# A change to a kernel

A Trainium2 kernel in Tile for eight cores. Each change is traced through the code before it is run; then its result is given, and at the end why.

## The inputs

From the reference program:

~~~python
D_MODEL = 1024
BATCH = 1
SEQ = 512
DEPTH = 1
D_MIX = D_MODEL
D_CONV = D_MIX // 2
D_ATTN = D_MIX - D_CONV
CONV_WIDTH = 3
CONV_GROUPS = 8
HEAD_DIM = 64
V_DIM = 2 * HEAD_DIM
N_HEADS = D_ATTN // V_DIM
Q_WIDTH = N_HEADS * 2 * HEAD_DIM
D_IN = 3 * D_CONV + 2 * Q_WIDTH + N_HEADS * V_DIM
Q_BLOCK = 128
N_EXPERT_GROUPS = 4
EXPERTS_PER_GROUP = 8
TOP_K = 2
D_EXPERT = D_MODEL // 2
EPS = 1e-6
kernel_name = "hymba_conv_diffattn_hmoe_layer"
_drawn_inputs = setup_float32
def setup_float32(seed: int = 0) -> dict:
    key = jax.random.key(0)
    ks = jax.random.split(key, 20)
    f32 = jnp.float32
    G, E, F = N_EXPERT_GROUPS, EXPERTS_PER_GROUP, D_EXPERT
    def nrm(k, shape, scale):
        return jax.random.normal(k, shape, f32) * scale
    return {
        "x": nrm(ks[0], (BATCH, SEQ, D_MODEL), 1.0),
        "attn_norm_g": 1.0 + nrm(ks[1], (DEPTH, D_MODEL), 0.02),
        "w_in": nrm(ks[2], (DEPTH, D_MODEL, D_IN), D_MODEL ** -0.5),
        "conv_w": nrm(ks[3], (DEPTH, CONV_WIDTH, D_CONV), CONV_WIDTH ** -0.5),
        "conv_out_g": 1.0 + nrm(ks[4], (DEPTH, D_CONV), 0.02),
        "q_norm_g": 1.0 + nrm(ks[5], (DEPTH, HEAD_DIM), 0.02),
        "k_norm_g": 1.0 + nrm(ks[6], (DEPTH, HEAD_DIM), 0.02),
        "lambda_q1": nrm(ks[7], (DEPTH, HEAD_DIM), 0.1),
        "lambda_k1": nrm(ks[8], (DEPTH, HEAD_DIM), 0.1),
        "lambda_q2": nrm(ks[9], (DEPTH, HEAD_DIM), 0.1),
        "lambda_k2": nrm(ks[10], (DEPTH, HEAD_DIM), 0.1),
        "attn_subln_g": 1.0 + nrm(ks[11], (DEPTH, V_DIM), 0.02),
        "w_out": nrm(ks[12], (DEPTH, D_MIX, D_MODEL), D_MIX ** -0.5),
        "ffn_norm_g": 1.0 + nrm(ks[13], (DEPTH, D_MODEL), 0.02),
        "w_router_group": nrm(ks[14], (DEPTH, D_MODEL, G), D_MODEL ** -0.5),
        "w_router_expert": nrm(ks[15], (DEPTH, D_MODEL, G * E), D_MODEL ** -0.5),
        "w_exp_gate": nrm(ks[16], (DEPTH, G, E, D_MODEL, F), D_MODEL ** -0.5),
        "w_exp_up": nrm(ks[17], (DEPTH, G, E, D_MODEL, F), D_MODEL ** -0.5),
        "w_exp_down": nrm(ks[18], (DEPTH, G, E, F, D_MODEL), F ** -0.5),
    }
def setup_float32(seed=0):
    import zlib
    import numpy as np
    out = dict(_drawn_inputs(seed))
    spreads = {}
    factors = {'conv_out_g': 9.578,
     'q_norm_g': 2.965,
     'k_norm_g': 3.057,
     'lambda_q2': 4.067,
     'lambda_k2': 6.71,
     'attn_subln_g': 11.789,
     'lambda_q1': 8.0,
     'lambda_k1': 8.0,
     'ffn_norm_g': 5.679}
    for name, (base, spread) in spreads.items():
        noise = np.random.default_rng([zlib.crc32(name.encode()), seed]).standard_normal(out[name].shape)
        drawn = base * np.exp(spread * noise) if base else spread * noise
        out[name] = __import__('jax').numpy.asarray(drawn.astype(out[name].dtype))
    for name, factor in factors.items():
        out[name] = (out[name] * factor).astype(out[name].dtype)
    return out
def setup_inputs():
    return {k: jnp.asarray(v).astype(jnp.bfloat16) for k, v in setup_float32(0).items()}
~~~

## The kernel

This version passes the check below.

~~~python
import numpy as np
import ml_dtypes
import concourse.bass as bass
from concourse.replica_groups import get_cc_xor_peer_info
from concourse import mybir
F32 = mybir.dt.float32
BF = mybir.dt.bfloat16
AF = mybir.ActivationFunctionType
OP = mybir.AluOpType
AX = mybir.AxisListType
G = [list(range(8))]
EPS = 1e-6
CAP = 64
ORD = [0, 2, 1, 3]
def input_shard_spec():
    e = (None, ("core_a", "core_b"), "hbm", None, None)
    return {"w_exp_gate": e, "w_exp_up": e, "w_exp_down": e}
def _consts():
    c = np.zeros((128, 864), np.float32)
    i = np.arange(128)
    c[:, 0:128] = np.eye(128)
    c[:, 128:256] = (i[:, None] < i[None, :])
    c[:, 256:384] = 1.0
    c[:, 384:512] = (i[:, None] % 64 == i[None, :] % 64)
    c[:, 512:576] = np.arange(64)[None, :]
    for h in range(2):
        for t in range(64):
            c[64 * h + t, 576 + 128 * h + 32 * (t // 16) + t % 16] = 1.0
    c[i, 832 + i % 16] = 1.0
    return c.astype(ml_dtypes.bfloat16)
def _thr():
    t = np.zeros((8, 128, 2), np.float32)
    for p in range(8):
        t[p, :, 0] = 0
        t[p, :, 1] = 1000 if p % 2 else -1000
    return t
def kernel(tc, ins, outs):
    nc = tc.nc
    V, A, PE, PO, SP = nc.vector, nc.scalar, nc.tensor, nc.gpsimd, nc.sync
    out = outs[0]
    x = ins["x"][0]
    w_in = ins["w_in"][0]
    w_out = ins["w_out"][0]
    wg = ins["w_exp_gate"][0, 0]
    wu = ins["w_exp_up"][0, 0]
    wd = ins["w_exp_down"][0, 0]
    ctab = nc.inline_tensor(_consts(), name="ctab")
    ttab = nc.inline_tensor(_thr(), name="ttab")
    pid = SP.partition_id()
    head = pid // 2
    vb = V.partition_id() % 2
    pp_ = PO.partition_id()
    pb = PE.partition_id() % 2
    from contextlib import ExitStack
    ET = mybir.EngineType
    with ExitStack() as es:
        P = es.enter_context(tc.sbuf_pool(name="main", bufs=1))
        ew = es.enter_context(tc.sbuf_pool(name="ew", bufs=1))
        att_cm = tc.sbuf_pool(name="att", bufs=1)
        S = att_cm.__enter__()
        es.enter_context(tc.manual_schedule(engines={ET.PE, ET.DVE, ET.Activation, ET.SP}))
        A.preload_act_table_set("natural_log_exp_and_others")
        z = P.tile([128, 512], BF, name="z")
        PO.memset(z[:], 0.0)
        xs = S.tile([128, 4, 1024], BF, name="xs")
        W = S.tile([128, 8, 576], BF, name="W")
        wv = w_in.rearrange("(k p) c -> p k c", p=128)
        idt = P.tile([128, 128], BF, name="idt")
        va = S.tile([8, 128], BF, name="va")
        A.dma_start(out=idt[:], in_=ctab[:, 0:128])
        A.dma_start(out=va[:], in_=ins["attn_norm_g"][0].rearrange("(k p) -> k p", p=128))
        for t in range(4):
            SP.dma_start(out=xs[:, t, :], in_=x[t * 128:(t + 1) * 128, :])
        for kk in range(0, 8, 4):
            for j in range(3):
                SP.dma_start(out=W[:, kk:kk + 4, 128 * j:128 * j + 128], in_=wv[:, kk:kk + 4, bass.ds(1536 + 512 * j + head * 128, 128)])
        cst = P.tile([128, 736], BF, name="cst")
        woC = P.tile([128, 4, 1024], BF, name="woC")
        def ldC(c):
            SP.dma_start(out=woC[:, c, :], in_=w_out[0:512, :].rearrange("(r c q) d -> c r q d", c=4, q=16)[c])
        woA = P.tile([128, 4, 1024], BF, name="woA")
        def ldA(i):
            SP.dma_start(out=woA[:, 2 * i:2 * i + 2], in_=w_out[512 + 256 * i:768 + 256 * i, :].rearrange("(h p) d -> p h d", p=128))
        vb_ = S.tile([10, 128], BF, name="vb_")
        vec2 = S.tile([4, 2, 64], BF, name="vec2")
        thr = P.tile([128, 2], F32, name="thr")
        def ldS(i):
            if i == 0:
                SP.dma_start(out=vb_[0:8, :], in_=ins["ffn_norm_g"][0].rearrange("(k p) -> k p", p=128))
            elif i < 3:
                SP.dma_start(out=vb_[7 + i:8 + i, :].rearrange("p (j d) -> p j d", j=2), in_=ins[("q_norm_g", "k_norm_g")[i - 1]][0:1, :].unsqueeze(1).broadcast_to((1, 2, 64)))
            elif i == 3:
                SP.dma_start(out=vec2[0:3], in_=ins["conv_w"][0, :, bass.ds(pid * 64, 64)].unsqueeze(1).broadcast_to((3, 2, 64)))
            elif i == 4:
                SP.dma_start(out=vec2[3:4], in_=ins["conv_out_g"][:, bass.ds(pid * 64, 64)].unsqueeze(1).broadcast_to((1, 2, 64)))
            else:
                SP.dma_start(out=thr[:], in_=ttab[bass.ds(pid, 1)].rearrange("o p c -> (o p) c"))
        for j in range(3):
            SP.dma_start(out=W[:, :, 384 + 64 * j:448 + 64 * j], in_=wv[:, :, bass.ds(512 * j + pid * 64, 64)])
            ldS(j)
        lq = S.tile([128, 4, 64], BF, name="lq")
        def ldL(j):
            n = ["lambda_q1", "lambda_k1", "lambda_q2", "lambda_k2"][j]
            SP.dma_start(out=lq[:, j, :], in_=ins[n][0:1, :].broadcast_to((128, 64)))
        for j in range(4):
            ldC(j)
            if j < 3:
                ldS(3 + j)
        ldL(0)
        ldA(0)
        for j in range(1, 4):
            ldL(j)
        gs = P.tile([128, 128], BF, name="gs")
        SP.dma_start(out=gs[:], in_=ins["attn_subln_g"][0:1, :].broadcast_to((128, 128)))
        SP.dma_start(out=cst[:], in_=ctab[:, 128:864])
        xo = P.tile([128, 512], BF, name="xo")
        xov = x.rearrange("(j i s q) d -> s i j q d", j=2, i=2, s=8)
        wrs = [P.tile([128, 4, 2 * n], BF, name="wr%d" % n) for n in (4, 32)]
        wrg = P.tile([128, 4, 2], BF, name="wrg")
        def ldx(h, i):
            PO.dma_start(out=xo[64 * h + 32 * i:64 * h + 32 * i + 32, :], in_=xov[bass.ds(pp_, 1), i, :, :, 512 * h:512 * h + 512].rearrange("o j q d -> (o j) q d"))
        WG = ew.tile([128, 4, 8, 512], BF, name="WG")
        WU = ew.tile([128, 4, 8, 512], BF, name="WU")
        Wg = [WG[:, e] for e in range(4)]
        Wu = [WU[:, e] for e in range(4)]
        def ldw(i, lo=0, hi=8):
            e = i // 2
            t_, s_ = ((Wg, wg), (Wu, wu))[i % 2]
            while lo < hi:
                n = min(4, hi - lo)
                SP.dma_start(out=t_[e][:, lo:lo + n, :], in_=s_[e].rearrange("(k p) f -> p k f", p=128)[:, lo:lo + n, :])
                lo += n
        ldw(0, 0, 4)
        def gate(i, src, k=0):
            e = i // 2
            PO.tensor_copy((Wg, Wu)[i % 2][e][0:1, k, 0:1], src)
        identb = idt[:]
        ut = cst[:, 0:128]
        onesb = cst[:, 128:256]
        identf = P.tile([128, 128], F32, name="identf")
        PO.tensor_copy(identf[:], idt[:])
        o64 = S.tile([128, 128], F32, name="o64")
        PO.memset(o64[:], 0.0)
        PO.memset(o64[0:64, 0:64], 1.0 / 64)
        PO.memset(o64[64:128, 64:128], 1.0 / 64)
        epst = P.tile([128, 1], F32, name="epst")
        PO.memset(epst[:], EPS)
        uT = S.tile([128, 258], F32, name="uT")
        PO.memset(uT[0:64, 0:2], 0.0)
        kq = S.tile([128, 128], F32, name="kq")
        PO.iota(kq[:], pattern=[[1, 128]], base=0, channel_multiplier=-1, allow_small_or_imprecise_dtypes=True)
        mask = S.tile([128, 512], F32, name="mask")
        PO.memset(mask[:, 0:256], 0.0)
        ff = P.tile([128, 128], F32, name="ff")
        iof = P.tile([128, 64, 8], BF, name="iof")
        def rstd(dst, src, scale, n=128):
            A.activation(dst, src, AF.Ln, bias=epst[0:n, :], scale=scale)
            A.activation(dst, dst, AF.Exp, scale=-0.5)
        kO = S.tile([128, 256], F32, name="kO")
        vO = S.tile([128, 256], F32, name="vO")
        kP = P.tile([128, 256], F32, name="kP")
        vP = P.tile([128, 256], F32, name="vP")
        rA = P.tile([128, 2, 8, 32], BF, name="rA")
        rC = P.tile([128, 4, 128], BF, name="rC")
        mA = P.tile([128, 2, 8, 2, 16], BF, name="mA")
        mC = P.tile([64, 8, 2, 4, 16], BF, name="mC")
        gf = P.tile([128, 10], F32, name="gf")
        gwr = P.tile([128, 4, 2, 36], F32, name="gwr")
        ps_cm = tc.psum_pool(name="ps1", bufs=1)
        Q = ps_cm.__enter__()
        if True:
            def bank(tag, bufs=1, dt=F32, n=512):
                return Q.tile([128, n], dt, name=tag, tag=tag, bufs=bufs)
            def warm(n, dst):
                for i in range(n):
                    PE.matmul(dst, z[:, 0:128], z[:], start=True, stop=True)
            dum = bank("sps", bufs=2)
            warm(4, dum[:])
            PE.matmul(dum[:], z[:, bass.ds(pb * 128, 128)], z[:], start=True, stop=True)
            vp = Q.tile([128, 8], BF, name="vp", tag="tp", bufs=2)
            PE.transpose(vp[:], va[:], idt[0:8, 0:8])
            gT = S.tile([128, 8], F32, name="gT")
            V.tensor_copy(gT[:], vp[:])
            sx = S.tile([128, 4], F32, name="sx")
            junk = S.tile([128, 1024], BF, name="junk")
            xT = S.tile([128, 8, 512], BF, name="xT")
            xh = S.tile([128, 8, 512], BF, name="xh")
            xl = S.tile([128, 8, 512], BF, name="xl")
            for t in range(4):
                tp = Q.tile([128, 8, 128], BF, name="tp", tag="tp", bufs=2) if t < 2 else Q.tile([128, 8, 128], BF, name="tp", tag=("cps", "bps")[t - 2], bufs=1)
                for k in range(8):
                    PE.transpose(tp[:, k, :], xs[:, t, 128 * k:128 * k + 128], identb)
                if t == 1:
                    A.copy(xT[:, :, 128 * t:128 * t + 128], tp[:])
                else:
                    V.tensor_copy(xT[:, :, 128 * t:128 * t + 128], tp[:])
            for k in range(8):
                if k % 3 == 2:
                    A.activation(xh[:, k, :], xT[:, k, :], AF.Identity, scale=gT[:, k:k + 1])
                else:
                    V.tensor_scalar(xh[:, k, :], xT[:, k, :], gT[:, k:k + 1], None, op0=OP.mult)
            for t in range(4):
                A.activation(junk[:], xs[:, t, :], AF.Square, scale=1.0 / 32, accum_out=sx[:, t:t + 1])
            rx = S.tile([128, 4], F32, name="rx")
            rstd(rx[:], sx[:], 1.0)
            for k in range(8):
                V.scalar_tensor_tensor(xl[:, k, :], xT[:, k, :], gT[:, k:k + 1], xh[:, k, :], op0=OP.mult, op1=OP.subtract)
            ex = S.tile([128, 4], F32, name="ex")
            V.tensor_scalar(ex[:], sx[:], EPS, EPS, op0=OP.add, op1=OP.mult)
            exq = S.tile([128, 2, 1], F32, name="exq")
            V.tensor_copy(exq[:], ex[:].rearrange("p (t b) -> p t b", b=2)[:, :, bass.ds(vb, 1)])
            rxq = S.tile([128, 2, 1], F32, name="rxq")
            V.tensor_copy(rxq[:], rx[:].rearrange("p (t b) -> p t b", b=2)[:, :, bass.ds(vb, 1)])
            rx2 = S.tile([128, 4], F32, name="rx2")
            V.tensor_tensor(rx2[:], rx[:], rx[:], OP.mult)
            qkv = [bank("qkv0"), bank("qkv1")]
            def projq(xx, first, last, ks=range(8)):
                for k in ks:
                    for t in range(2):
                        PE.matmul(qkv[t][:, 0:384], xx[:, k, bass.ds(pb * 128 + 256 * t, 128)], W[:, k, 0:384], start=(first and k == 0), stop=(last and k == 7))
            cps = bank("cps")
            bps = bank("bps")
            cdst = (cps[:, 0:256], bps[:, 0:256], cps[:, 256:512])
            def convp(j, xx, first, last):
                c0 = 384 + 64 * j
                for k in range(8):
                    for h in range(2):
                        PE.matmul(cdst[j][64 * h:64 * h + 64, :], W[:, k, c0:c0 + 64], xx[:, k, 256 * h:256 * h + 256],
                                  start=(first and k == 0), stop=(last and k == 7), skip_group_check=True)
            projq(xh, True, False)
            projq(xl, False, True, range(6))
            vp2 = Q.tile([128, 10], BF, name="vp2", tag="tp", bufs=2)
            PE.transpose(vp2[:], vb_[:], idt[0:10, 0:10])
            V.tensor_copy(gf[:], vp2[:])
            vp3 = Q.tile([128, 4], BF, name="vp3", tag="tp", bufs=2)
            PE.transpose(vp3[:], vec2[:].rearrange("p j d -> p (j d)"), idt[0:4, 0:4])
            vT2 = S.tile([128, 4], F32, name="vT2")
            V.tensor_copy(vT2[:], vp3[:])
            gqk = S.tile([128, 1], F32, name="gqk")
            V.scalar_tensor_tensor(gqk[:], gf[:, 8:9], 0.125, gf[:, 9:10], op0=OP.mult, op1=OP.mult)
            projq(xl, False, True, range(6, 8))
            convp(0, xh, True, False)
            convp(0, xl, False, True)
            lp = S.tile([128, 2, 64], F32, name="lp")
            lqv = lq[:].rearrange("p (j i) d -> p i j d", i=2)
            bm = S.tile([128, 2, 4, 64], F32, name="bm")
            PO.tensor_copy(bm[:, 0], rx2[:].unsqueeze(2).broadcast_to((128, 4, 64)))
            PO.tensor_copy(bm[:, 1], ex[:].unsqueeze(2).broadcast_to((128, 4, 64)))
            for j in range(2):
                PO.tensor_scalar(mask[:, 256 + 128 * j:384 + 128 * j], kq[:], thr[:, j:j + 1], -1e30, op0=OP.is_gt, op1=OP.mult)
            PO.tensor_tensor(lp[:], lqv[:, 0], lqv[:, 1], OP.mult)
            g8 = S.tile([128, 128], F32, name="g8")
            PO.tensor_scalar(g8[:], gs[:], 0.8, None, op0=OP.mult)
            sq = S.tile([128, 2, 256], F32, name="sq")
            ss = S.tile([128, 2, 4], F32, name="ss")
            kn = S.tile([128, 2, 256], F32, name="kn")
            for t in range(2):
                A.activation(sq[:, t], qkv[t][:, 0:256], AF.Square, scale=0.125)
                V.tensor_reduce(ss[:, t], sq[:, t].rearrange("p (c d) -> p c d", c=4), AX.X, OP.add)
            for t in range(2):
                A.activation(ss[:, t], ss[:, t], AF.Ln, bias=exq[:, t])
            A.activation(ss[:], ss[:], AF.Exp, scale=-0.5)
            for t in range(2):
                V.tensor_scalar(vO[:, 128 * t:128 * t + 128], qkv[t][:, 256:384], rxq[:, t], None, op0=OP.mult)
            def normed(c0):
                for t in range(2):
                    V.tensor_tensor(kn[:, t, 64 * c0:64 * c0 + 128].rearrange("p (c d) -> p c d", d=64), qkv[t][:, 64 * c0:64 * c0 + 128].rearrange("p (c d) -> p c d", d=64),
                                    ss[:, t, c0:c0 + 2].unsqueeze(2).broadcast_to((128, 2, 64)), OP.mult)
            normed(2)
            normed(0)
            V.tensor_copy(woA[0:1, 2, 0:1], kn[0:1, 1, 127:128])
            tk = Q.tile([128, 256], F32, name="tpk", tag="tp", bufs=2)
            for t in range(2):
                PE.transpose(tk[:, 128 * t:128 * t + 128], kn[:, t, 128:256], identf[:])
            u0 = S.tile([128, 256], F32, name="u0")
            A.copy(u0[:], cps[:, 0:256])
            A.activation(kO[:], tk[:], AF.Identity, scale=gqk[:])
            tq = Q.tile([128, 256], F32, name="tpq", tag="tp", bufs=2)
            for t in range(2):
                PE.transpose(tq[:, 128 * t:128 * t + 128], kn[:, t, 0:128], identf[:])
            qT = S.tile([128, 256], F32, name="qT")
            V.tensor_copy(qT[:], tq[:])
            c1_cm = tc.collective(replica_groups=G, shared_outs=[kP[:], vP[:], rC[:], rA[:]], sems=4)
            cc = c1_cm.__enter__()
            for arm in tc.SwitchCoreId([ET.Pool], n=128):
                pi = get_cc_xor_peer_info(arm.logical, 1, node_id_4=arm.node_id_4)
                for d_, s_, sm in ((kP, kO, cc.sems[0]), (vP, vO, cc.sems[1])):
                    cc.remote_dma(d_[:], s_[:], remote_sem=sm, pid=pi.peer_pid, routing_id=pi.peer_routing_id, dma_engine_mask=pi.peer_dma_mask)
                assert pi.peer_dma_mask == 0xFFFF
            cc.wait_inc(cc.sems[0], 16, acquire=[kP[:]])
            cc.wait_inc(cc.sems[1], 16, acquire=[vP[:]])
            ldA(1)
            SP.dma_start(out=wrg[:], in_=ins["ffn_norm_g"][0].rearrange("(j p k) -> p j k", j=4, k=2))
            for w, n in zip(wrs, ("group", "expert")):
                SP.dma_start(out=w[:], in_=ins["w_router_" + n][0].rearrange("(j p k) c -> p j (k c)", j=4, k=2))
            for i in range(3):
                ldw(i, 4 * (i == 0))
            ldw(3, 0, 2)
            ls = S.tile([128, 2], F32, name="ls")
            V.tensor_reduce(ls[:], lp[:], AX.X, OP.add)
            A.activation(ls[:], ls[:], AF.Exp)
            nlam = S.tile([128, 1], F32, name="nlam")
            V.scalar_tensor_tensor(nlam[:], ls[:, 1:2], -0.2, ls[:, 0:1], op0=OP.add, op1=OP.subtract)
            PO.tensor_copy(ff[:], cst[:, 256:384])
            iofi = PO.tensor_copy(iof[:], cst[:, 384:448].unsqueeze(2).broadcast_to((128, 64, 8)))
            with tc.issue_after(iofi.ins):
                for h in range(2):
                    for i in range(2):
                            ldx(h, i)
            for w, o, n in zip(wrs, (0, 4), (4, 32)):
                PO.tensor_tensor(gwr[:, :, :, o:o + n], w[:].rearrange("p j (k c) -> p j k c", k=2), wrg[:].unsqueeze(3).broadcast_to((128, 4, 2, n)), OP.mult)
            ps_ = S.tile([128, 2, 768], F32, name="p_")
            nm = S.tile([128, 4], F32, name="nm")
            l = S.tile([128, 4], F32, name="l")
            offs = [(0, 256), (256, 512)]
            sps = {}
            def score(t, c, who):
                if who == 0:
                    sps[t, c] = bank("sps", bufs=2) if t == 0 else bank("tp", bufs=2)
                for b in range(t + 1):
                    PE.matmul(sps[t, c][:, 256 * b + 128 * who:256 * b + 128 * who + 128], qT[64 * c:64 * c + 64, 128 * t:128 * t + 128],
                              (kO, kP)[who][64 * c:64 * c + 64, 128 * b:128 * b + 128], start=True, stop=True, skip_group_check=True)
            def smax(t, c):
                o, n = offs[t]
                j = 2 * t + c
                V.tensor_tensor_reduce(ps_[:, c, o:o + n], sps[t, c][:, 0:n], mask[:, 512 - n:512], scale=-1.0, scalar=3e38, op0=OP.add, op1=OP.min, accum_out=nm[:, j:j + 1])
                A.activation(ps_[:, c, o:o + n], ps_[:, c, o:o + n], AF.Exp, bias=nm[:, j:j + 1], scale=-1.0, accum_out=l[:, j:j + 1])
            el = S.tile([128, 2], F32, name="el")
            def mkdg(t):
                rl = S.tile([128, 1], F32, name="rl%d" % t)
                V.reciprocal(rl[:], l[:, 2 * t + 1:2 * t + 2])
                V.scalar_tensor_tensor(rl[:], rl[:], nlam[:], l[:, 2 * t:2 * t + 1], op0=OP.mult, op1=OP.mult)
                o, n = offs[t]
                V.scalar_tensor_tensor(ps_[:, 0, o:o + n], ps_[:, 1, o:o + n], rl[:], ps_[:, 0, o:o + n], op0=OP.mult, op1=OP.add)
                V.scalar_tensor_tensor(el[:, t:t + 1], l[:, 2 * t:2 * t + 1], EPS, l[:, 2 * t:2 * t + 1], op0=OP.mult, op1=OP.mult)
            rb = bps[:, 256:512]
            for h in range(2):
                for t in range(2):
                    PE.matmul(rb[64 * h:64 * h + 64, 128 * t:128 * t + 128], bm[:, 0, 2 * h + t, :], identf[:], start=True, stop=True, skip_group_check=True)
            V.tensor_tensor(u0[:], u0[:], rb, OP.mult)
            for t in range(2):
                for c in range(2):
                    score(t, c, 0)
            for t in range(2):
                for c in range(2):
                    score(t, c, 1)
            convp(2, xh, True, False)
            convp(2, xl, False, True)
            convp(1, xh, True, False)
            convp(1, xl, False, True)
            smax(0, 0)
            smax(0, 1)
            smax(1, 0)
            smax(1, 1)
            mkdg(0)
            V.tensor_tensor(uT[:, 2:258], u0[:], cps[:, 256:512], OP.mult)
            V.tensor_copy(uT[64:128, 0:2], uT[0:64, 256:258])
            y = S.tile([128, 256], F32, name="y")
            A.activation(y[:], uT[:, 2:258], AF.Identity, scale=vT2[:, 2:3])
            mkdg(1)
            V.scalar_tensor_tensor(y[:], uT[:, 1:257], vT2[:, 1:2], y[:], op0=OP.mult, op1=OP.add)
            V.scalar_tensor_tensor(y[:], uT[:, 0:256], vT2[:, 0:1], y[:], op0=OP.mult, op1=OP.add)
            V.tensor_tensor(y[:], y[:], bps[:, 0:256], OP.mult)
            ysq = S.tile([128, 256], F32, name="ysq")
            pts = {}
            def amat(t):
                o, n = offs[t]
                pt = bank("sps", bufs=2)
                for kb in range(n // 128):
                    PE.transpose(pt[:, 128 * kb:128 * kb + 128], ps_[:, 0, o + 128 * kb:o + 128 * kb + 128], identf[:])
                pts[t] = pt
            on, ops = {}, {}
            def pv(t):
                n = offs[t][1]
                op = bank("tp", bufs=2)
                for kb in range(n // 128):
                    PE.matmul(op[:, 0:128], pT[t][:, 128 * kb:128 * kb + 128], (vO, vP)[kb % 2][:, 128 * (kb // 2):128 * (kb // 2) + 128], start=(kb == 0), stop=(kb == n // 128 - 1))
                ops[t] = op
            def subln(t):
                so = S.tile([128, 1], F32, name="so%d" % t)
                jo = S.tile([128, 128], F32, name="jo%d" % t)
                A.activation(jo[:], ops[t][:, 0:128], AF.Square, accum_out=so[:])
                A.activation(so[:], so[:], AF.Ln, bias=el[:, t:t + 1], scale=1.0 / 128)
                A.activation(so[:], so[:], AF.Exp, scale=-0.5)
                on[t] = S.tile([128, 128], F32, name="on%d" % t)
                V.scalar_tensor_tensor(on[t][:], ops[t][:, 0:128], so[:], g8[:], op0=OP.mult, op1=OP.mult)
            def tpo(t):
                oT = bank("sps", bufs=2)
                PE.transpose(oT[:, 0:128], on[t][:], identf[:])
                oTv = oT[:, 0:128].rearrange("p (s q) -> p s q", q=16)
                A.copy(mA[:, 0, :, t, :], oTv)
                V.tensor_tensor(mA[:, 1, :, t, :], oTv, mA[:, 0, :, t, :], OP.subtract)
            ms = bank("qkv0")
            pT = [S.tile([128, 256], F32, name="pT0"), S.tile([128, 512], F32, name="pT1")]
            def convms():
                PE.matmul(ms[:, 0:256], o64[:], ysq[:], start=False, stop=True, skip_group_check=True)
            ry = S.tile([128, 256], F32, name="ry")
            amat(0)
            A.copy(pT[0][:], pts[0][:, 0:256])
            amat(1)
            pv(0)
            A.copy(pT[1][:, 0:256], pts[1][:, 0:256])
            A.copy(pT[1][:, 256:512], pts[1][:, 256:512])
            A.activation(ysq[:], y[:], AF.Square)
            for h in range(2):
                for t in range(2):
                    PE.matmul(ms[64 * h:64 * h + 64, 128 * t:128 * t + 128], bm[:, 1, 2 * h + t, :], identf[:], start=(t == 0), stop=False, skip_group_check=True)
            pv(1)
            convms()
            subln(0)
            subln(1)
            A.activation(ry[:], ms[:, 0:256], AF.Ln)
            A.activation(ry[:], ry[:], AF.Exp, scale=-0.5)
            V.scalar_tensor_tensor(y[:], y[:], vT2[:, 3:4], ry[:], op0=OP.mult, op1=OP.mult)
            tpo(0)
            tpo(1)
            def mv(h, j):
                return mC[:, :, j].rearrange("p s (b t) q -> p t b s q", t=2)[:, h]
            yv = [y[64 * h:64 * h + 64, :].rearrange("p (b s q) -> p b s q", b=2, s=8) for h in range(2)]
            for h in range(2):
                A.copy(mv(h, 0), yv[h])
                V.tensor_tensor(mv(h, 1), yv[h], mv(h, 0), OP.subtract)
            warm(7, bank("qkv1")[:])
            gate(3, mA[0:1, 0, 7, 1, 15:16], 2)
            ldw(3, 2, 4)
            gate(3, mC[0:1, 7, 0, 3, 15:16], 4)
            ldw(3, 4, 8)
            ldw(4, 0, 7)
            s1, s2 = cc.sems[2:4]
            i2 = cc.remote_dma_broadcast_einops(rA[:], mA[:].rearrange("p l s t q -> p l s (t q)"), remote_sem=s2, rearrange="R p l S f -> S p l R f")
            i1 = cc.remote_dma_broadcast_einops(rC[:], mC[:].rearrange("p s l a q -> p s (l a q)"), remote_sem=s1, rearrange="R (c q) S f -> S (R q) c f", sizes={"q": 16})
            cc.wait_inc(s2, i2, acquire=[rA[:]])
            cc.wait_inc(s1, i1, acquire=[rC[:]])
            c1_cm.__exit__(None, None, None)
        att_cm.__exit__(None, None, None)
        ed = es.enter_context(tc.sbuf_pool(name="ed", bufs=1, reuse_waits="tile"))
        WD = ed.tile([128, 4, 4, 1024], BF, name="WD")
        Wd = [WD[:, e] for e in range(4)]
        hown = P.tile([128, 512], F32, name="hown")
        hb = P.tile([128, 512], BF, name="hb")
        hl_ = P.tile([128, 512], BF, name="hl_")
        ev = [P.tile([128, 4, 512], BF, name="ev%d" % h) for h in range(2)]
        cmb = P.tile([64, 8, 5], F32, name="cmb")
        cb = P.tile([128, 4, 5], F32, name="cb")
        with tc.sbuf_pool(name="own", bufs=1, reuse_waits="tile") as S:
            hp = [bank("cps"), bank("qkv1")]
            def hmm(c, lh, w, first=False, last=False):
                for h in range(2):
                    PE.matmul(hp[c][64 * h:64 * h + 64, 0:256], lh, w[:, 512 * h + 256 * c:512 * h + 256 * c + 256], start=first, stop=last, skip_group_check=True)
            for hd in range(4):
                for hl in range(2):
                    for c in range(2):
                        hmm(c, rA[:, hl, 2 * hd:2 * hd + 2].rearrange("p b f -> p (b f)"), woA[:, hd, :], first=(hd == 0 and hl == 0))
            for c in range(2):
                for r in range(4):
                    for hl in range(2):
                        hmm(c, rC[:, r, 64 * hl:64 * hl + 64], woC[:, r, :], last=(r == 3 and hl == 1))
            hTs = [S.tile([128, 2, 128], F32, name="hTs%d" % c) for c in range(2)]
            lg = bank("bps")[0:64, 0:36]
            jh = S.tile([128, 512], F32, name="jh")
            sh = S.tile([128, 1], F32, name="sh")
            hTp = []
            for c in range(2):
                cs = slice(256 * c, 256 * c + 256)
                V.tensor_tensor(hown[:, cs], hp[c][:, 0:256], xo[:, cs], OP.add)
                A.copy(hb[:, cs], hown[:, cs])
                hT = bank("tp", bufs=2)
                for k in range(2):
                    PE.transpose(hT[:, 128 * k:128 * k + 128], hown[:, cs].rearrange("p (n k) -> p k n", k=2)[:, k], identf[:])
                hTp.append(hT)
            for c in range(2):
                (V.tensor_copy, A.copy)[c](hTs[c][:].rearrange("p k f -> p (k f)"), hTp[c][:, 0:256])
            A.activation(jh[:], hown[:], AF.Square, scale=1.0 / 32, accum_out=sh[:])
            gate(4, hb[0:1, 511:512], 7)
            ldw(4, 7, 8)
            ldw(6, 0, 1)
            PO.tensor_tensor(hl_[:], hown[:], hb[:], OP.subtract)
            fs = bank("qkv0")[:, 0:1]
            rh = S.tile([128, 1], F32, name="rh")
            for c in range(2):
                for k in range(2):
                    for h in range(2):
                        PE.matmul(lg, hTs[c][:, k, 64 * h:64 * h + 64], gwr[:, 2 * h + c, k, :], start=(c == 0 and k == 0 and h == 0), stop=(c == 1 and k == 1 and h == 1))
            PE.matmul(fs, ff[:], sh[:], start=True, stop=True)
            rstd(rh[:], fs, 1.0)
            gm = S.tile([64, 1], F32, name="gm")
            V.tensor_reduce(gm[:], lg[:, 0:4], AX.X, OP.max)
            pen = S.tile([64, 4], F32, name="pen")
            V.tensor_scalar(pen[:], lg[:, 0:4], gm[:], -1e30, op0=OP.is_lt, op1=OP.mult)
            M = S.tile([64, 32], F32, name="M")
            V.tensor_tensor(M[:].rearrange("p (g e) -> p g e", g=4), lg[:, 4:36].rearrange("p (g e) -> p g e", g=4), pen[:].unsqueeze(2).broadcast_to((64, 4, 8)), OP.add)
            m8 = S.tile([64, 8], F32, name="m8")
            V.max(m8[:], M[:])
            r64 = rh[0:64, :]
            ng = [S.tile([64, 1], F32, name="ng%d" % i) for i in range(2)]
            eg = S.tile([64, 4], F32, name="eg")
            den = [S.tile([64, 1], F32, name="den%d" % i) for i in range(2)]
            dn2 = S.tile([64, 1], F32, name="dn2")
            ee = S.tile([64, 32], F32, name="ee")
            mk = S.tile([64, 32], F32, name="mk")
            V.tensor_scalar(ng[0][:], gm[:], -1.0, r64, op0=OP.mult, op1=OP.mult)
            A.activation(eg[:], lg[:, 0:4], AF.Exp, bias=ng[0][:], scale=r64, accum_out=den[0][:])
            V.tensor_scalar(ng[1][:], m8[:, 0:1], -1.0, r64, op0=OP.mult, op1=OP.mult)
            last_exp = A.activation(ee[:], M[:], AF.Exp, bias=ng[1][:], scale=r64)
            V.tensor_scalar(mk[:], M[:], m8[:, 1:2], None, op0=OP.is_ge)
            V.reciprocal(den[0][:], den[0][:])
            V.tensor_copy(cmb[:, :, 4], r64.broadcast_to((64, 8)))
            V.tensor_tensor_reduce(ee[:], ee[:], mk[:], scale=1.0, scalar=0.0, op0=OP.mult, op1=OP.add, accum_out=den[1][:])
            V.reciprocal(dn2[:], den[1][:])
            V.tensor_scalar(cmb[:, :, 0:4], ee[:].rearrange("p (s e) -> p s e", e=4), dn2[:], den[0][:], op0=OP.mult, op1=OP.mult)
            gate(6, den[1][0:1, 0:1], 1)
            ldw(6, 1, 8)
            ldw(5)
            ldw(7)
            for o, n in ((0, 512), (512, 256), (768, 256)):
                for e in range(4):
                    SP.dma_start(out=Wd[e][:, :, o:o + n], in_=wd[e].rearrange("(k p) f -> p k f", p=128)[:, :, o:o + n])
            dum = bank("sps", bufs=2)
            for i in range(6):
                PE.matmul(dum[:], z[:, 0:128], z[:], start=True, stop=True)
            PE.matmul(dum[0:32, 0:32], mk[:], identf[0:64, 0:32], start=True, stop=True)
            with tc.collective(replica_groups=G, shared_outs=[ev[0][:], ev[1][:], cb[:]], sems=2) as cc:
                s1, s2 = cc.sems
                inc = 0
                for h in range(2):
                    inc += cc.remote_dma_broadcast_einops(ev[h][:], hb[64 * h:64 * h + 64, :], remote_sem=s1, repeat="R (a q) f -> S (R q) a f", sizes={"a": 4})
                i2 = cc.remote_dma_broadcast_einops(cb[:], cmb[:], remote_sem=s2, rearrange="R (a q) S e -> S (R q) a e", sizes={"a": 4})
                cc.wait_inc(s1, inc, acquire=[ev[0][:], ev[1][:]])
                cc.wait_inc(s2, i2, acquire=[cb[:]])
        ps_cm.__exit__(None, None, None)
        with tc.sbuf_pool(name="moe", bufs=1, reuse_waits="tile") as S, tc.psum_pool(name="ps3", bufs=1) as Q:
            with tc.issue_after(last_exp.ins):
                A.preload_act_table_set("silu_and_others")
            CH = [(0, 512), (512, 256), (768, 256)]
            NC = range(len(CH))
            fA = Q.tile([128, 512], F32, name="fin", tag="w", bufs=2)
            fB = Q.tile([128, 512], F32, name="fin", tag="w", bufs=2)
            fins = [fA[:, 0:512], fB[:, 0:256], fB[:, 256:512]]
            def residual():
                for h, f in enumerate((fA, fB)):
                    ph = cst[:, 448 + 128 * h:576 + 128 * h]
                    PE.matmul(f[:], ph, hb[:], start=True, stop=False, skip_group_check=True)
                    PE.matmul(f[:], ph, hl_[:], start=False, stop=False, skip_group_check=True)
            residual()
            asg = S.tile([128, 4, 4], BF, name="asg")
            V.tensor_scalar(asg[:], cb[:, :, 0:4], 0.0, None, op0=OP.is_gt)
            pp = Q.tile([128, 4, 4], F32, name="pp", tag="dn", bufs=2)
            PE.matmul(pp[:], ut, asg[:], start=True, stop=False, skip_group_check=True)
            for a in range(3):
                for b in range(a + 1, 4):
                    PE.matmul(pp[:, b, :], onesb, asg[:, a, :], start=False, stop=(a == 2), skip_group_check=True)
            pos = S.tile([128, 16], BF, name="pos")
            pn = S.tile([128, 4, 4], F32, name="pn")
            V.tensor_scalar(pn[:], asg[:], -2048.0, 2048.0, op0=OP.mult, op1=OP.add)
            V.tensor_tensor(pos[:].rearrange("p (a e) -> p a e", a=4), pp[:], pn[:], OP.add)
            posf = S.tile([128, 4, 4], F32, name="posf")
            lim = S.tile([128, 7], F32, name="lim")
            PO.iota(lim[:], pattern=[[CAP, 7]], base=CAP, channel_multiplier=0, allow_small_or_imprecise_dtypes=True)
            rhm = S.tile([128, 2, 2, 4], BF, name="rhm")
            PO.tensor_copy(rhm[:].rearrange("p i a e -> p (i a) e"), cb[:, :, 4:5].broadcast_to((128, 4, 4)))
            cbb = S.tile([128, 16], BF, name="cbb")
            PO.tensor_copy(cbb[:].rearrange("p (a e) -> p a e", a=4), cb[:, :, 0:4])
            sl = [S.tile([128, CAP, 2, 4], BF, name="sl%d" % i) for i in range(2)]
            sr = [S.tile([128, CAP, 2, 4], BF, name="sr%d" % i) for i in range(2)]
            sw = [S.tile([128, CAP, 2, 4], BF, name="sw%d" % i) for i in range(2)]
            sae = "p s a e -> p s (a e)"
            for i in range(2):
                V.tensor_tensor(sl[i][:].rearrange(sae), iof[:], pos[:, 8 * i:8 * i + 8].unsqueeze(1).broadcast_to((128, CAP, 8)), OP.is_equal)
            for i in range(2):
                V.tensor_tensor(sr[i][:].rearrange(sae), sl[i][:].rearrange(sae), rhm[:, i].rearrange("p a e -> p (a e)").unsqueeze(1).broadcast_to((128, CAP, 8)), OP.mult)
            for i in range(2):
                PO.tensor_tensor(sw[i][:].rearrange(sae), sl[i][:].rearrange(sae), cbb[:, 8 * i:8 * i + 8].unsqueeze(1).broadcast_to((128, CAP, 8)), OP.mult)
            sel = [sr[a // 2][:, :, a % 2].rearrange("p s e -> p e s") for a in range(4)]
            selw = [sw[a // 2][:, :, a % 2].rearrange("p s e -> p e s") for a in range(4)]
            fo = [S.tile([128, 4, n], BF, name="fo%d" % n_) for n_, n in enumerate((512, 256, 256))]
            V.tensor_tensor(posf[:], pp[:], pn[:], OP.add)
            cnt = S.tile([128, 1], F32, name="cnt")
            XT = S.tile([128, 8, 256], BF, name="XT")
            for dk in range(8):
                xp = Q.tile([128, 512], F32, name="xp", tag="yp", bufs=4)
                for a in range(4):
                    PE.matmul(xp[:, 0:256].rearrange("p (e s) -> p e s", e=4), ev[dk // 4][:, a, 128 * (dk % 4):128 * (dk % 4) + 128], sel[a], start=(a == 0), stop=(a == 3))
                if dk % 2:
                    A.activation(XT[:, dk, :], xp[:, 0:256], AF.Identity, scale=gf[:, dk:dk + 1])
                else:
                    V.tensor_scalar(XT[:, dk, :], xp[:, 0:256], gf[:, dk:dk + 1], None, op0=OP.mult)
            selT = S.tile([128, 2, 4, 128], BF, name="selT")
            def mkselT(pr):
                st = Q.tile([128, 4, 128], BF, name="st", tag="dn", bufs=2)
                for a in range(4):
                    for j in range(2):
                        PE.transpose(st[64 * j:64 * j + 64, a, :], selw[a][:, 2 * pr + j], identb)
                V.tensor_copy(selT[:, pr], st[:])
            act = S.tile([128, 4, 4, CAP], BF, name="act")
            yS = [S.tile([128, 4, n + (2 if i == 0 else 0)], BF, name="yS%d" % i) for i, (o, n) in enumerate(CH)]
            yR = [S.tile([128, 4, n + (2 if i == 0 else 0)], BF, name="yR%d" % i) for i, (o, n) in enumerate(CH)]
            PO.memset(yS[0][:, :, 512:514], 0.0)
            mkselT(0)
            mkselT(1)
            for e in range(4):
                gu = Q.tile([128, 2, 4, CAP], F32, name="gu", tag="yp", bufs=4)
                for i, w in enumerate((Wg[e], Wu[e])):
                    for f in range(4):
                        for dk in range(8):
                            PE.matmul(gu[:, i, f, :], w[:, dk, 128 * f:128 * f + 128], XT[:, dk, 64 * e:64 * e + 64], start=(dk == 0), stop=(dk == 7))
                sg = S.tile([128, 4, CAP], F32, name="sg", tag="sg", bufs=2)
                A.activation(sg[:], gu[:, 0], AF.Silu)
                V.tensor_tensor(act[:, e], sg[:], gu[:, 1], OP.mult)
                if e == 0:
                    cp = Q.tile([128, 4], F32, name="cp", tag="dn", bufs=2)
                    for a in range(4):
                        PE.matmul(cp[:], onesb, asg[:, a, :], start=(a == 0), stop=(a == 3))
                    V.tensor_reduce(cnt[:], cp[:], AX.X, OP.max)
                    V.tensor_scalar(lim[:], lim[:], cnt[:], None, op0=OP.is_lt)
                    V.tensor_reduce(cnt[:], lim[:], AX.X, OP.add)
                    V.tensor_copy(yS[0][:, 0, 512:513], cnt[:])
            oS = [S.tile([128, n], BF, name="oS%d" % i) for i, (o, n) in enumerate(CH)]
            dns = {}
            def down(i, pr):
                o, n = CH[i]
                dn = Q.tile([128, 512], F32, name="dn", tag="dn", bufs=2)
                for f in range(4):
                    for j in range(2):
                        PE.matmul(dn[64 * j:64 * j + 64, 0:n], act[:, 2 * pr + j, f, :], Wd[2 * pr + j][:, f, o:o + n], start=(f == 0), stop=(f == 3), skip_group_check=True)
                ds_ = S.tile([128, 512], BF, name="dns", tag="dns", bufs=6)
                if pr == 0:
                    A.copy(ds_[:, 0:n], dn[:, 0:n])
                else:
                    V.tensor_copy(ds_[:, 0:n], dn[:, 0:n])
                dns[i, pr] = ds_
            yps = {}
            def scat0(i):
                n = CH[i][1]
                for a in range(4):
                    yps[i, a] = Q.tile([128, 512], F32, name="yp", tag="yp", bufs=4)
                    PE.matmul(yps[i, a][:, 0:n], selT[:, 0, a, :], dns[i, 0][:, 0:n], start=True, stop=False)
            def scat1(i):
                n = CH[i][1]
                for a in range(4):
                    PE.matmul(yps[i, a][:, 0:n], selT[:, 1, a, :], dns[i, 1][:, 0:n], start=False, stop=True)
                    (A.copy, V.tensor_copy)[a % 2](yS[i][:, a, 0:n], yps[i, a][:, 0:n])
            ov_ = out[0].rearrange("(a p) d -> p a d", a=4)
            def fold(i):
                n = CH[i][1]
                for a in range(4):
                    PE.matmul(fins[i][32 * a:32 * a + 32, :], cst[:, 704:736], yR[i][:, a, 0:n], start=False, stop=True, skip_group_check=True, tile_position=(0, 32 * a))
            def evac(i):
                A.copy(oS[i][:], fins[i])
            cx = {}
            def opencc():
                cx["cm"] = tc.collective(replica_groups=G, shared_outs=[t[:] for t in yR] + [t[16:128] for t in fo], sems=7)
                cx["cc"] = cx["cm"].__enter__()
            def a2a(i):
                cc = cx["cc"]
                i1 = cc.remote_dma_broadcast_einops(yR[i][:], yS[i][:], remote_sem=cc.sems[i], rearrange="R (S q) a f -> S (R q) a f", sizes={"q": 16})
                cc.wait_inc(cc.sems[i], i1, acquire=[yR[i][:]])
            def own0(i):
                for a in range(4):
                    V.tensor_copy(fo[i][0:16, ORD[a], :], oS[i][32 * a:32 * a + 16, :])
            def send(i):
                cc = cx["cc"]
                for arm in tc.SwitchCoreId([ET.Pool], n=128):
                    me = arm.logical % 8
                    base = arm.logical - me
                    if me:
                        pi = get_cc_xor_peer_info(arm.logical, me, node_id_4=arm.node_id_4)
                        for a in range(4):
                            cc.remote_dma(fo[i][16 * me:16 * me + 16, ORD[a], :], oS[i][32 * a:32 * a + 16, :], remote_sem=cc.sems[3 + i], pid=pi.peer_pid, routing_id=pi.peer_routing_id, dma_engine_mask=pi.peer_dma_mask, local_sem=cc.sems[6])
                        if i == 2:
                            cc.wait_inc(cc.sems[6], 12 * pi.peer_dma_mask.bit_count(), acquire_for_writing=[t[:] for t in oS], block_collective=True)
                    else:
                        tot = sum(get_cc_xor_peer_info(base + r, r, node_id_4=arm.node_id_4).peer_dma_mask.bit_count() for r in range(1, 8))
                        cc.wait_inc(cc.sems[3 + i], 4 * tot, acquire=[fo[i][16:128]])
            def store():
                with tc.If(pid == 0):
                    for i, (o, n) in enumerate(CH):
                        SP.dma_start(out=ov_[:, :, o:o + n], in_=fo[i][:])
                cx["cm"].__exit__(None, None, None)
            opencc()
            down(0, 0)
            down(0, 1)
            scat0(0)
            down(1, 0)
            scat1(0)
            a2a(0)
            down(1, 1)
            scat0(1)
            down(2, 0)
            scat1(1)
            a2a(1)
            down(2, 1)
            scat0(2)
            fold(0)
            evac(0)
            scat1(2)
            send(0)
            a2a(2)
            fold(1)
            evac(1)
            send(1)
            own0(0)
            own0(1)
            fold(2)
            evac(2)
            send(2)
            own0(2)
            store()
            def exchange():
                opencc()
                for i in NC:
                    a2a(i)
                for i in NC:
                    fold(i)
                    evac(i)
                    send(i)
                    own0(i)
                store()
            flp = Q.tile([1, 128], BF, name="flp", tag="dn", bufs=2)
            PE.transpose(flp[:], yR[0][:, 0, 512:513], identb)
            fl = S.tile([1, 1], F32, name="fl")
            fli = S.tile([1, 1], mybir.dt.int32, name="fli")
            V.tensor_reduce(fl[:], flp[:], AX.X, OP.max)
            V.tensor_copy(fli[:], fl[:])
            extra = nc.values_load(fli[0:1, 0:1], min_val=0, max_val=7)
            pxe = S.tile([128, 4, 1], BF, name="pxe")
            cbe = S.tile([128, 4, 1], BF, name="cbe")
            slx = S.tile([128, 4, CAP], BF, name="slx")
            slw = S.tile([128, 4, CAP], BF, name="slw")
            rhx = S.tile([64, 1], F32, name="rhx")
            xg = S.tile([64, 1024], F32, name="xg")
            XTx = S.tile([128, 8, CAP], BF, name="XTx")
            sgx = S.tile([64, 512], F32, name="sgx")
            acx = S.tile([64, 512], BF, name="acx")
            aTx = S.tile([128, 4, CAP], BF, name="aTx")
            sTx = S.tile([64, 4, 128], BF, name="sTx")
            dnx = S.tile([64, 512], BF, name="dnx")
            def bk(tag, n, dt=F32, p=64):
                return Q.tile([p, n], dt, name="x" + tag, tag=tag, bufs={"dn": 2, "yp": 4}[tag])
            with tc.If(extra > 0):
                for i in NC:
                    V.memset(yS[i][:], 0.0)
                with tc.For_i(0, extra):
                    V.tensor_scalar(posf[:], posf[:], -float(CAP), None, op0=OP.add)
                    with tc.For_i(0, 4) as ie:
                        V.tensor_copy(pxe[:], posf[:, :, bass.ds(ie, 1)])
                        V.tensor_copy(cbe[:], cb[:, :, bass.ds(ie, 1)])
                        V.tensor_tensor(slx[:], iof[:, :, 0].unsqueeze(1).broadcast_to((128, 4, CAP)), pxe[:].broadcast_to((128, 4, CAP)), OP.is_equal)
                        V.tensor_tensor(slw[:], slx[:], cbe[:].broadcast_to((128, 4, CAP)), OP.mult)
                        rq = bk("yp", 1)
                        for a in range(4):
                            PE.matmul(rq[:], slx[:, a, :], rhm[:, a // 2, a % 2, 0:1], start=(a == 0), stop=(a == 3))
                        V.tensor_copy(rhx[:], rq[:])
                        for hh in range(2):
                            gx = bk("yp", 512)
                            for a in range(4):
                                PE.matmul(gx[:], slx[:, a, :], ev[hh][:, a, :], start=(a == 0), stop=(a == 3))
                            V.tensor_scalar(xg[:, 512 * hh:512 * hh + 512], gx[:], rhx[:], None, op0=OP.mult)
                        xq = bk("yp", 512, p=128)[:].rearrange("p (k s) -> p k s", k=8)
                        for dk in range(8):
                            PE.transpose(xq[:, dk, :], xg[:, 128 * dk:128 * dk + 128], identf[0:64, 0:64])
                        V.tensor_tensor(XTx[:], xq, gf[:, 0:8].unsqueeze(2).broadcast_to((128, 8, CAP)), OP.mult)
                        gus = []
                        for w in (WG, WU):
                            gq = bk("yp", 512)
                            for dk in range(8):
                                PE.matmul(gq[:], XTx[:, dk, :], w[:, bass.ds(ie, 1), dk, :].rearrange("p o f -> p (o f)"), start=(dk == 0), stop=(dk == 7))
                            gus.append(gq)
                        A.activation(sgx[:], gus[0][:], AF.Silu)
                        V.tensor_tensor(acx[:], sgx[:], gus[1][:], OP.mult)
                        aq = bk("yp", 256, BF, 128)
                        for f in range(4):
                            PE.transpose(aq[:, CAP * f:CAP * f + CAP], acx[:, 128 * f:128 * f + 128], idt[0:64, 0:64])
                        V.tensor_copy(aTx[:].rearrange("p f s -> p (f s)"), aq[:])
                        sq_ = bk("yp", 512, BF)
                        for a in range(4):
                            PE.transpose(sq_[:, 128 * a:128 * a + 128], slw[:, a, :], identb)
                        V.tensor_copy(sTx[:].rearrange("p a t -> p (a t)"), sq_[:])
                        for i, (o, n) in enumerate(CH):
                            dq = bk("yp", 512)
                            for f in range(4):
                                PE.matmul(dq[:, 0:n], aTx[:, f, :], WD[:, bass.ds(ie, 1), f, o:o + n].rearrange("p o f -> p (o f)"), start=(f == 0), stop=(f == 3))
                            V.tensor_copy(dnx[:, 0:n], dq[:, 0:n])
                            for a in range(4):
                                yp = bk("yp", 512, p=128)
                                PE.matmul(yp[:, 0:n], sTx[:, a, :], dnx[:, 0:n], start=True, stop=True)
                                V.tensor_tensor(yS[i][:, a, 0:n], yS[i][:, a, 0:n], yp[:, 0:n], OP.add)
                exchange()
~~~

## The check

Each version is built for the chip and then run in the instruction-level simulator with its race detector on. The run must end, and the outputs must be finite and agree with the reference within bounds. A version can fail by a data race, a semaphore race, a deadlock, NaN or inf, wrong values, a read of memory that it has not written, or a refusal by the build. The simulator fills memory that was never written with NaN and refuses most reads of bytes that still belong to an earlier tile. Tile gives a tile its slot at its first write; tiles of one tag take their slots in the order in which the code first writes them, while other ready work may be reordered; a deadlock over slots is found when the kernel is built.

## Change 1, to the kernel above

~~~diff
--- before.py
+++ after.py
@@ -402,10 +402,10 @@
             A.copy(pT[1][:, 0:256], pts[1][:, 0:256])
             A.copy(pT[1][:, 256:512], pts[1][:, 256:512])
             A.activation(ysq[:], y[:], AF.Square)
+            pv(1)
             for h in range(2):
                 for t in range(2):
                     PE.matmul(ms[64 * h:64 * h + 64, 128 * t:128 * t + 128], bm[:, 1, 2 * h + t, :], identf[:], start=(t == 0), stop=False, skip_group_check=True)
-            pv(1)
             convms()
             subln(0)
             subln(1)
@@ -588,8 +588,7 @@
             def mkselT(pr):
                 st = Q.tile([128, 4, 128], BF, name="st", tag="dn", bufs=2)
                 for a in range(4):
-                    for j in range(2):
-                        PE.transpose(st[64 * j:64 * j + 64, a, :], selw[a][:, 2 * pr + j], identb)
+                    PE.transpose(st[:, a, :], selw[a][:, 2 * pr:2 * pr + 2], identb)
                 V.tensor_copy(selT[:, pr], st[:])
             act = S.tile([128, 4, 4, CAP], BF, name="act")
             yS = [S.tile([128, 4, n + (2 if i == 0 else 0)], BF, name="yS%d" % i) for i, (o, n) in enumerate(CH)]
@@ -677,22 +676,16 @@
                         SP.dma_start(out=ov_[:, :, o:o + n], in_=fo[i][:])
                 cx["cm"].__exit__(None, None, None)
             opencc()
-            down(0, 0)
-            down(0, 1)
-            scat0(0)
-            down(1, 0)
-            scat1(0)
-            a2a(0)
-            down(1, 1)
-            scat0(1)
-            down(2, 0)
-            scat1(1)
-            a2a(1)
-            down(2, 1)
-            scat0(2)
-            fold(0)
-            evac(0)
-            scat1(2)
+            for i in NC:
+                down(i, 0)
+                down(i, 1)
+                scat0(i)
+                if i == 2:
+                    fold(0)
+                    evac(0)
+                scat1(i)
+                if i < 2:
+                    a2a(i)
             send(0)
             a2a(2)
             fold(1)
~~~

### Trace

1. The diff, hunk by hunk.
 - Hunk 1 moves `pv(1)` ahead of the four matmuls that seed `ms`. It touches tag `tp` (bufs 2), tag `qkv0`, `pT[1]`, `bm` and `ysq`.
 - Hunk 2 replaces, in `mkselT`, two transposes of `[128, 64]` per `a` by one transpose of `selw[a][:, 2 * pr:2 * pr + 2]`, written to `st[:, a, :]` (tag `dn`).
 - Hunk 3 turns the interleaved `down`/`scat` sequence into a loop over `i`. It touches tags `dn` (2), `dns` (6) and `yp` (4), plus `yS`, `yR`, `fins`, and the semaphores of `a2a` and `send`.

2. Hunk 1, slots. Does `pv(1)` now take a `tp` slot that something later must free? From `tpk` to `op1`, the `tp` writes run `tpk`, `tpq`, `sps[1,0]`, `sps[1,1]`, `op0`, `op1`. The slot of `op0` follows `sps[1,0]`, whose only reader is `smax(1, 0)`. The slot of `op1` follows `sps[1,1]`, read by `smax(1, 1)`. Both `smax` calls stand well before `amat(0)` in the printed order, and none of their inputs depends on `pv(1)`. The `ms` matmuls allocate from `qkv0`, not `tp`, so the first-write order within each tag is unchanged.

3. Hunk 1, data. `pv(1)` reads `pT[1]` in four blocks of 128 columns, with `vO, vP, vO, vP`. The two `A.copy(pT[1]...)` lines precede it in the text, and ScalarE needs nothing from the moved matmuls to run them. `vP` is acquired by `cc.wait_inc(cc.sems[1], 16, acquire=[vP[:]])`.
 The seeds to `ms` use `start=(t == 0)` per partition half. In half h=0, t=0 writes columns 0:128 with start. t=1 then writes columns 128:256 without it, whose bits were cleared, so it overwrites. Half h=1 is another pair of quadrants. `convms()` then adds over all 256 columns and still stands after the seeds. `pv(1)` writes a `tp` bank, so its `start=(kb == 0)` cannot clear bits in the `qkv0` bank; the Trainium skill's PSUM page bounds the cleared region to the one bank holding the output. `subln` and `convms` see the same operands as before.

4. Hunk 2, indices. `sw[i]` is `[128, 64, 2, 4]`, so `selw[a]` is `[128, 4, 64]` with e step 1 and s step 8 elements. For pr=1, a=3, the slice `2:4` gives `[128, 2, 64]`. Read in order, it gives column j·64+s, which is slot s of expert 2+j. The removed pair put expert 2·pr+j at `st[64 * j:64 * j + 64, a, :]`, which is the same row. `down` places expert 2·pr+j at `dn[64 * j:64 * j + 64, ...]`, so `selT` and `dns` still agree row for row.

5. Hunk 2, legality. Is a two-dimensional free pattern acceptable as the transposed operand? In `PE.transpose(vp[:], va[:], idt[0:8, 0:8])` an `[8, 128]` input gives a `[128, 8]` output, so the data supplies the 128 columns and the identity streams. Here the data has 2·64 = 128 columns and 128 partitions, the identity is 128×128, and the output is `[128, 128]`: the sizes fit the array.
 Dim 0 still steps one row; e and s are steps of 1 and 8 elements inside the row, with last element 63·8+7 = 511, inside 512. The Trainium skill's SBUF page gives an operand one start address and up to four step/count pairs, so the pattern encodes. Whether the builder compares the input's rank with the output's is not printed. Matmuls here already take multi-dimensional moving operands (`asg[:]`, `sel[a]`), but no other transpose takes such an input. That remains a build risk without a shown failure.

6. Hunk 2, PSUM. `st[:, a, :]` is 128 bf16 columns, unit step, starting at byte 256·a, so pairs are aligned words. The four outputs total 1024 bytes, inside one 2 KiB bank. A transpose overwrites and nothing accumulates there, so cleared bits do no harm. Every element of `st` is written before `V.tensor_copy(selT[:, pr], st[:])`. All 128 partitions of `sw` come from the Pool multiply, so no unwritten byte enters.

7. Hunk 3, slots. New order: D00, D01, S0(0), S1(0), a2a(0), D10, D11, S0(1), S1(1), a2a(1), D20, D21, S0(2), fold(0), evac(0), S1(2).
 - `dn`: each tile is emptied by the copy inside its own `down`. D10 takes the slot of D00, whose `A.copy` is earlier on ScalarE.
 - `dns`: six tiles for six slots, so there is no reuse.
 - `yp`: S0(0) takes four banks following the `gu` tiles, whose readers precede. S0(1) needs the copies in S1(0); those come earlier and depend only on S1(0)'s matmuls. S0(2) likewise follows S1(1).
 PSUM stays at 2 (`w`) + 2 (`dn`) + 4 (`yp`) = 8 banks.

8. Hunk 3, cycle check on the manually ordered queues. On TensorE, S1(0) now waits directly for D01's VectorE copy, where D10 used to fill the gap: a stall, not a cycle. On VectorE the order is copy D01, copies S1(0) for a=1,3, copy D11, copies S1(1), copy D21, copies S1(2). On ScalarE it is D00, S1(0) for a=0,2, D10, S1(1), D20, evac(0), S1(2). Each entry's matmul precedes it on TensorE, in the same relative order.

9. Hunk 3, exchange. Can `fold(0)` wait on something behind itself? It reads `yR[0]`, acquired by `cc.wait_inc(cc.sems[i], i1, acquire=[yR[i][:]])` in a2a(0). That needs every core's `yS[0]`, written by S1(0) before any fold on every core. fold(0) still precedes S1(2), as before. Also, a2a(2) follows `send(0)`, which needs only `evac(0)`. The Pool sequence a2a(0), a2a(1), send(0), a2a(2), send(1), send(2) is identical, so semaphores 0 to 6 receive the same increments in the same order.

10. Hunk 3, values. S0(i) opens each group with start=True in its own bank, and S1(i) closes it. No other start lands in those banks between: D11 and D20 write `dn`, and fold(0) writes `w`. In the middle trip i=1, `yps[1, a]` gets pr 0 then pr 1, with n=256. The flag column `yS[0][:, 0, 512:513]` is written before `opencc()`, outside the copied `0:n`, and still precedes a2a(0). For i=2 the loop skips a2a, and the retained line `a2a(2)` follows S1(2), so each a2a occurs once.

11. Weighing. The reorderings preserve slot order, producers and the Pool sequence. The riskiest new access is the transpose of `[128, 2, 64]`. Its values are closed by the e-then-s order matching `dn`'s rows; only its acceptance by the builder is left unseen. The forecast is that the version passes, with a build refusal as the chief alternative.

Verdict before the run: it passes the check (chance of passing: 80 in 100).

### Result

The version was refused by the build.

~~~text
AssertionError: matmul: the stationary operand (lhsT) lowers to [[512, 128], [1, 2], [8, 64]], which must be a [K, M] pattern with exactly one free dimension (got 3 dims including the partition dim); slice or rearrange lhsT so its free dims merge (the compiler back end: "RHS AP can only have one free dimension")
~~~

## Trying a fix

The message refuses the stationary operand of a matmul because it has two free dimensions. Its numbers fit `selw[a][:, 2 * pr:2 * pr + 2]` in `mkselT`: a partition row of `sw` holds 64·2·4 = 512 elements, hence [512, 128]; the two experts step by 1, hence [1, 2]; the 64 slots step by 2·4 = 8, hence [8, 64]. Step 5 found that the pattern encodes, but a transpose takes its data as `lhsT`, which allows one free dimension. The removed lines passed one expert, [8, 64] alone. Merging needs the expert step to equal 64 times the slot step; here it is 1 against 512. A repair must store `sw` with the slots innermost, giving steps 64 and 1. Only `mkselT` reads `selw`, so this keeps one transpose per `a`; `sel` is a moving operand and stays.

~~~diff
--- before.py
+++ after.py
@@ -563,5 +563,5 @@
             sl = [S.tile([128, CAP, 2, 4], BF, name="sl%d" % i) for i in range(2)]
             sr = [S.tile([128, CAP, 2, 4], BF, name="sr%d" % i) for i in range(2)]
-            sw = [S.tile([128, CAP, 2, 4], BF, name="sw%d" % i) for i in range(2)]
+            sw = [S.tile([128, 2, 4, CAP], BF, name="sw%d" % i) for i in range(2)]
             sae = "p s a e -> p s (a e)"
             for i in range(2):
@@ -570,7 +570,7 @@
                 V.tensor_tensor(sr[i][:].rearrange(sae), sl[i][:].rearrange(sae), rhm[:, i].rearrange("p a e -> p (a e)").unsqueeze(1).broadcast_to((128, CAP, 8)), OP.mult)
             for i in range(2):
-                PO.tensor_tensor(sw[i][:].rearrange(sae), sl[i][:].rearrange(sae), cbb[:, 8 * i:8 * i + 8].unsqueeze(1).broadcast_to((128, CAP, 8)), OP.mult)
+                PO.tensor_tensor(sw[i][:].rearrange("p a e s -> p s (a e)"), sl[i][:].rearrange(sae), cbb[:, 8 * i:8 * i + 8].unsqueeze(1).broadcast_to((128, CAP, 8)), OP.mult)
             sel = [sr[a // 2][:, :, a % 2].rearrange("p s e -> p e s") for a in range(4)]
-            selw = [sw[a // 2][:, :, a % 2].rearrange("p s e -> p e s") for a in range(4)]
+            selw = [sw[a // 2][:, a % 2] for a in range(4)]
             fo = [S.tile([128, 4, n], BF, name="fo%d" % n_) for n_, n in enumerate((512, 256, 256))]
             V.tensor_tensor(posf[:], pp[:], pn[:], OP.add)
@@ -589,5 +589,5 @@
                 st = Q.tile([128, 4, 128], BF, name="st", tag="dn", bufs=2)
                 for a in range(4):
-                    PE.transpose(st[:, a, :], selw[a][:, 2 * pr:2 * pr + 2], identb)
+                    PE.transpose(st[:, a, :], selw[a][:, 2 * pr:2 * pr + 2].rearrange("p e s -> p (e s)"), identb)
                 V.tensor_copy(selT[:, pr], st[:])
             act = S.tile([128, 4, 4, CAP], BF, name="act")
~~~

The slice now has steps 64 and 1 with 64 slots, so it merges into [1, 128], and column 64·j + s is still slot s of expert 2·pr + j. `sw` keeps 512 elements a row, so space is unchanged. The Pool product keeps its [128, 64, 8] shape and only its output steps change. Left open is a second fault behind the build refusal, in the moved `pv(1)` or the loop over `i`; their slot orders and Pool sequence hold, so a pass is likely. Chance of passing: 90 in 100.

The patched version passed the check.

The run confirms the cure for the check: the build accepts the merged operand and the version passes; it was not run on a chip. The fusion and both reorderings stay, and no other printed line needs mending. The contiguous Pool write of `sw` is given up. "A repair must store `sw` with the slots innermost" is too strong: passing one expert per transpose, as before the change, also gives one free dimension.

## Why change 1 failed

The rule that decides the case comes from the message: `lhsT` must be a `[K, M]` pattern with exactly one free dimension. Room in an operand for several step/count pairs does not relax it. Before the change, the loop `for j in range(2)` protected these lines, since it fixed the expert by an index and left only the slots as a free dimension. The order of the columns was right throughout.

On a chip. The build refuses this version, so no program exists and nothing reaches a chip.

The trace in hindsight. Step 5 went wrong. It asked the right question, but concluded "so the pattern encodes" from the general room for four step/count pairs in an operand. It then set moving operands, `asg[:]` and `sel[a]`, beside a stationary one as a partial precedent, and left the rest as "a build risk without a shown failure".

Its own `va` example had already placed the transposed data on the stationary side. The printed code offered contrary signs: every stationary operand in the passing kernel merges to one free dimension, for instance `rA[:, hl, 2 * hd:2 * hd + 2].rearrange("p b f -> p (b f)")`, `bm[:, 0, 2 * h + t, :]` and `selw[a][:, 2 * pr + j]`. The removed `j` loop was itself such a sign.

Step 5 also watched rank agreement between input and output, which is not what the message tests. Step 11 named the operand as riskiest, yet forecast a pass. The element order in step 4 was right, and the patched version relies on it. It also keeps hunks 1 and 3 as they were, and it passes with them. One aside in step 10 is off: in the new order D11 and D20 do not stand between any S0(i) and its S1(i), and only the matmuls of `fold(0)` do, for i=2; its conclusion holds all the same.

To carry over. When a change fuses several transposes or matmuls into one, find which operand is stationary, write out its step/count pairs and test whether its free dimensions merge into one; a multi-dimensional moving operand elsewhere is no precedent for it.
